# Attention pipeline regrouped into pairs of units, with a fourth probability buffer and a new PSUM order across the tensor, scalar and vector engines

A Trainium2 kernel in raw Bass, reviewed for correctness before it was run.

## The reference

~~~python
import jax
import jax.numpy as jnp
from jax import lax
import numpy as np
D_MODEL = 1024
BATCH = 1
SEQ = 256
DEPTH = 2
GRID_W = 64
CTX_LEN = 256
EPS = 1e-6
FOURIER_GROUPS = 4
FOURIER_GW = D_MODEL // 16
FOURIER_W = FOURIER_GROUPS * FOURIER_GW
CONV_W = D_MODEL // 4
CONV_K = 31
POOL_WINDOWS = (2, 4, 8, 16)
POOL_GW = D_MODEL // 16
POOL_W = len(POOL_WINDOWS) * POOL_GW
HEAD_DIM = 64
N_HEADS = D_MODEL // 128
N_KV_HEADS = N_HEADS // 4
Q_PER_KV = N_HEADS // N_KV_HEADS
Q_W = N_HEADS * HEAD_DIM
KV_W = N_KV_HEADS * HEAD_DIM
ROPE_THETA = 10000.0
Q_BLOCK = 128
N_BRANCH = 4
OFF_F = 0
OFF_C = OFF_F + FOURIER_W
OFF_P = OFF_C + 2 * CONV_W
OFF_Q = OFF_P + POOL_W
OFF_K = OFF_Q + Q_W
OFF_V = OFF_K + KV_W
OFF_G = OFF_V + KV_W
IN_W = OFF_G + N_BRANCH * D_MODEL
D_FF = ((8 * D_MODEL // 3 + 127) // 128) * 128
N_EXPERTS = 8
TOP_K = 2
D_FF_EXPERT = 7 * D_MODEL // 2
N_DENSE = (DEPTH + 1) // 2
N_MOE = DEPTH // 2
kernel_name = 'hybrid_parallel_fnet_conformer_pool_gqa_moe_dit'
def rmsnorm(x, g):
    xf = x.astype(jnp.float32)
    y = xf * lax.rsqrt(jnp.mean(xf * xf, axis=-1, keepdims=True) + EPS)
    return (y * g.astype(jnp.float32)).astype(x.dtype)
def modulation(cond, w_mod, b_mod):
    m = jax.nn.silu(cond) @ w_mod + b_mod
    return jnp.split(m, 6, axis=-1)
def axial_rope_tables(rows):
    n_freq = HEAD_DIM // 4
    freqs = ROPE_THETA ** (-jnp.arange(n_freq, dtype=jnp.float32) / n_freq)
    row = jnp.repeat(jnp.arange(rows, dtype=jnp.float32), GRID_W)
    col = jnp.tile(jnp.arange(GRID_W, dtype=jnp.float32), rows)
    ang_r = row[:, None] * freqs
    ang_c = col[:, None] * freqs
    return (jnp.cos(ang_r), jnp.sin(ang_r), jnp.cos(ang_c), jnp.sin(ang_c))
def _rotate_half(xh, cos, sin):
    x1, x2 = jnp.split(xh, 2, axis=-1)
    cos = cos[None, :, None, :]
    sin = sin[None, :, None, :]
    return jnp.concatenate([x1 * cos - x2 * sin, x1 * sin + x2 * cos], axis=-1)
def apply_axial_rope(x, rope):
    cos_r, sin_r, cos_c, sin_c = rope
    xf = x.astype(jnp.float32)
    half = HEAD_DIM // 2
    out = jnp.concatenate([_rotate_half(xf[..., :half], cos_r, sin_r),
                           _rotate_half(xf[..., half:], cos_c, sin_c)], axis=-1)
    return out.astype(x.dtype)
def q_heads(proj, q_norm_g):
    b, l = proj.shape[0], proj.shape[1]
    return rmsnorm(proj[..., OFF_Q:OFF_K].reshape(b, l, N_HEADS, HEAD_DIM), q_norm_g)
def kv_heads(proj_kv, k_norm_g):
    b, l = proj_kv.shape[0], proj_kv.shape[1]
    k = rmsnorm(proj_kv[..., :KV_W].reshape(b, l, N_KV_HEADS, HEAD_DIM), k_norm_g)
    v = proj_kv[..., KV_W:].reshape(b, l, N_KV_HEADS, HEAD_DIM)
    return k, v
def gqa_attend(qg, k, v):
    s = jnp.einsum('bqkgd,bskd->bkgqs', qg, k).astype(jnp.float32) * (HEAD_DIM ** -0.5)
    p = jax.nn.softmax(s, axis=-1).astype(v.dtype)
    return jnp.einsum('bkgqs,bskd->bqkgd', p, v)
def latent_attention(q, k_all, v_all):
    b, l = q.shape[0], q.shape[1]
    n_blocks = l // Q_BLOCK
    qb = q.reshape(b, n_blocks, Q_BLOCK, N_KV_HEADS, Q_PER_KV, HEAD_DIM).transpose(1, 0, 2, 3, 4, 5)
    ob = lax.map(lambda q_blk: gqa_attend(q_blk, k_all, v_all), qb)
    return ob.transpose(1, 0, 2, 3, 4, 5).reshape(b, l, Q_W)
def fourier_mix(u):
    b, l = u.shape[0], u.shape[1]
    ug = u.astype(jnp.float32).reshape(b, l, FOURIER_GROUPS, FOURIER_GW)
    f = jnp.fft.fft2(ug, axes=(1, 3), norm='ortho').real
    return f.reshape(b, l, FOURIER_W).astype(u.dtype)
def conv_module(u, conv_dw, conv_b, conv_norm_g):
    a, gate = jnp.split(u, 2, axis=-1)
    y = a * jax.nn.sigmoid(gate)
    y = lax.conv_general_dilated(
        y, conv_dw[:, None, :].astype(y.dtype), window_strides=(1,),
        padding=((CONV_K // 2, CONV_K // 2),),
        dimension_numbers=('NWC', 'WIO', 'NWC'), feature_group_count=CONV_W) + conv_b
    return jax.nn.silu(rmsnorm(y, conv_norm_g))
def pool_mix(u, pool_w, pool_scale):
    b, l = u.shape[0], u.shape[1]
    t = jnp.arange(l)
    uf = u.astype(jnp.float32)
    outs = []
    for i, w in enumerate(POOL_WINDOWS):
        xg = uf[..., i * POOL_GW:(i + 1) * POOL_GW]
        csum = jnp.concatenate([jnp.zeros((b, 1, POOL_GW), jnp.float32), jnp.cumsum(xg, axis=1)], axis=1)
        lo = jnp.clip(t - w // 2, 0, l)
        hi = jnp.clip(t + w // 2, 0, l)
        mean = (csum[:, hi] - csum[:, lo]) / (hi - lo).astype(jnp.float32)[None, :, None]
        outs.append(mean - xg)
    y = jnp.stack(outs, axis=2)
    y = jnp.einsum('blgc,gcd->blgd', y, pool_w.astype(jnp.float32)).reshape(b, l, POOL_W)
    return (y * pool_scale.astype(jnp.float32)).astype(u.dtype)
def merge_branches(proj, attn, lp):
    f = fourier_mix(proj[..., OFF_F:OFF_C]) @ lp['w_br_fourier']
    cv = conv_module(proj[..., OFF_C:OFF_P], lp['conv_dw'], lp['conv_b'], lp['conv_norm_g']) @ lp['w_br_conv']
    pl = pool_mix(proj[..., OFF_P:OFF_Q], lp['pool_w'], lp['pool_scale']) @ lp['w_br_pool']
    at = attn @ lp['w_br_attn']
    merged = sum(jax.nn.sigmoid(proj[..., OFF_G + i * D_MODEL:OFF_G + (i + 1) * D_MODEL]) * br
                 for i, br in enumerate((f, cv, pl, at)))
    return merged @ lp['w_out']
def swiglu(h, w1, w3, w2):
    return (jax.nn.silu(h @ w1) * (h @ w3)) @ w2
def moe_swiglu(h, router, w1, w3, w2):
    logits = (h @ router).astype(jnp.float32)
    top_v, top_i = lax.top_k(logits, TOP_K)
    wts = jax.nn.softmax(top_v, axis=-1)
    comb = jnp.sum(jax.nn.one_hot(top_i, N_EXPERTS, dtype=jnp.float32) * wts[..., None], axis=-2)
    return sum(comb[..., e:e + 1].astype(h.dtype) * swiglu(h, w1[e], w3[e], w2[e])
               for e in range(N_EXPERTS))
def channel_mixer(h, layer, ffn_w1, ffn_w3, ffn_w2, moe_router, moe_w1, moe_w3, moe_w2):
    j = layer // 2
    if layer % 2 == 0:
        return swiglu(h, ffn_w1[j], ffn_w3[j], ffn_w2[j])
    return moe_swiglu(h, moe_router[j], moe_w1[j], moe_w3[j], moe_w2[j])
def _normal(key, shape, scale):
    return jax.random.normal(key, shape, jnp.float32) * scale
def setup_inputs(seed: int = 0) -> dict:
    key = jax.random.key(seed)
    ks = jax.random.split(key, 28)
    L, D = DEPTH, D_MODEL
    return {
        'x': _normal(ks[0], (BATCH, SEQ, D), 1.0),
        'c': _normal(ks[1], (BATCH, D), 1.0),
        'ctx': _normal(ks[2], (BATCH, CTX_LEN, D), 1.0),
        'c_ctx': _normal(ks[3], (D,), 1.0),
        'w_mod': _normal(ks[4], (L, D, 6 * D), D ** -0.5),
        'b_mod': _normal(ks[5], (L, 6 * D), 0.02),
        'norm1_g': 1.0 + _normal(ks[6], (L, D), 0.02),
        'norm2_g': 1.0 + _normal(ks[7], (L, D), 0.02),
        'w_in': _normal(ks[8], (L, D, IN_W), D ** -0.5),
        'w_br_fourier': _normal(ks[9], (L, FOURIER_W, D), FOURIER_W ** -0.5),
        'conv_dw': _normal(ks[10], (L, CONV_K, CONV_W), CONV_K ** -0.5),
        'conv_b': _normal(ks[11], (L, CONV_W), 0.02),
        'conv_norm_g': 1.0 + _normal(ks[12], (L, CONV_W), 0.02),
        'w_br_conv': _normal(ks[13], (L, CONV_W, D), CONV_W ** -0.5),
        'pool_w': _normal(ks[14], (L, len(POOL_WINDOWS), POOL_GW, POOL_GW), POOL_GW ** -0.5),
        'pool_scale': 1.0 + _normal(ks[15], (L, POOL_W), 0.02),
        'w_br_pool': _normal(ks[16], (L, POOL_W, D), POOL_W ** -0.5),
        'q_norm_g': 1.0 + _normal(ks[17], (L, HEAD_DIM), 0.02),
        'k_norm_g': 1.0 + _normal(ks[18], (L, HEAD_DIM), 0.02),
        'w_br_attn': _normal(ks[19], (L, Q_W, D), Q_W ** -0.5),
        'w_out': _normal(ks[20], (L, D, D), D ** -0.5),
        'ffn_w1': _normal(ks[21], (N_DENSE, D, D_FF), D ** -0.5),
        'ffn_w3': _normal(ks[22], (N_DENSE, D, D_FF), D ** -0.5),
        'ffn_w2': _normal(ks[23], (N_DENSE, D_FF, D), D_FF ** -0.5),
        'moe_router': _normal(ks[24], (N_MOE, D, N_EXPERTS), D ** -0.5),
        'moe_w1': _normal(ks[25], (N_MOE, N_EXPERTS, D, D_FF_EXPERT), D ** -0.5),
        'moe_w3': _normal(ks[26], (N_MOE, N_EXPERTS, D, D_FF_EXPERT), D ** -0.5),
        'moe_w2': _normal(ks[27], (N_MOE, N_EXPERTS, D_FF_EXPERT, D), D_FF_EXPERT ** -0.5),
    }
def reference(x, c, ctx, c_ctx, w_mod, b_mod, norm1_g, norm2_g, w_in, w_br_fourier, conv_dw, conv_b,
              conv_norm_g, w_br_conv, pool_w, pool_scale, w_br_pool, q_norm_g, k_norm_g, w_br_attn, w_out,
              ffn_w1, ffn_w3, ffn_w2, moe_router, moe_w1, moe_w3, moe_w2):
    rows = x.shape[1] // GRID_W
    rope = axial_rope_tables(rows)
    xc = ctx
    for layer in range(DEPTH):
        lp = {
            'w_br_fourier': w_br_fourier[layer], 'conv_dw': conv_dw[layer], 'conv_b': conv_b[layer],
            'conv_norm_g': conv_norm_g[layer], 'w_br_conv': w_br_conv[layer], 'pool_w': pool_w[layer],
            'pool_scale': pool_scale[layer], 'w_br_pool': w_br_pool[layer], 'w_br_attn': w_br_attn[layer],
            'w_out': w_out[layer],
        }
        is_last = layer == DEPTH - 1
        w_in_l = w_in[layer]
        sh1, sc1, g1, sh2, sc2, g2 = [m[:, None, :] for m in modulation(c, w_mod[layer], b_mod[layer])]
        csh1, csc1, cg1, csh2, csc2, cg2 = modulation(c_ctx, w_mod[layer], b_mod[layer])
        hc = rmsnorm(xc, norm1_g[layer]) * (1 + csc1) + csh1
        if is_last:
            kc, vc = kv_heads(hc @ w_in_l[:, OFF_K:OFF_G], k_norm_g[layer])
        else:
            proj_c = hc @ w_in_l
            kc, vc = kv_heads(proj_c[..., OFF_K:OFF_G], k_norm_g[layer])
            qc = q_heads(proj_c, q_norm_g[layer])
            bc, lc = qc.shape[0], qc.shape[1]
            attn_c = gqa_attend(qc.reshape(bc, lc, N_KV_HEADS, Q_PER_KV, HEAD_DIM), kc, vc).reshape(bc, lc, Q_W)
        h = rmsnorm(x, norm1_g[layer]) * (1 + sc1) + sh1
        proj = h @ w_in_l
        q = apply_axial_rope(q_heads(proj, q_norm_g[layer]), rope)
        k, v = kv_heads(proj[..., OFF_K:OFF_G], k_norm_g[layer])
        k = apply_axial_rope(k, rope)
        attn = latent_attention(q, jnp.concatenate([k, kc], axis=1), jnp.concatenate([v, vc], axis=1))
        x = x + g1 * merge_branches(proj, attn, lp)
        h2 = rmsnorm(x, norm2_g[layer]) * (1 + sc2) + sh2
        x = x + g2 * channel_mixer(h2, layer, ffn_w1, ffn_w3, ffn_w2, moe_router, moe_w1, moe_w3, moe_w2)
        if not is_last:
            xc = xc + cg1 * merge_branches(proj_c, attn_c, lp)
            hc2 = rmsnorm(xc, norm2_g[layer]) * (1 + csc2) + csh2
            xc = xc + cg2 * channel_mixer(hc2, layer, ffn_w1, ffn_w3, ffn_w2, moe_router, moe_w1, moe_w3, moe_w2)
    return x
_drawn_inputs = setup_inputs
def setup_inputs(seed=0):
    import zlib
    import numpy as np
    out = dict(_drawn_inputs(seed))
    spreads = {}
    factors = {'norm1_g': 3.011,
     'conv_b': 4.17,
     'conv_norm_g': 4.052,
     'q_norm_g': 5.44,
     'k_norm_g': 3.236,
     'norm2_g': 2.821}
    for name, (base, spread) in spreads.items():
        noise = np.random.default_rng([zlib.crc32(name.encode()), seed]).standard_normal(out[name].shape)
        drawn = base * np.exp(spread * noise) if base else spread * noise
        out[name] = jnp.asarray(drawn.astype(out[name].dtype))
    for name, factor in factors.items():
        out[name] = (out[name] * factor).astype(out[name].dtype)
    return out
~~~

## The kernel before

This version passed the check below.

Parts that the change does not touch are left out, as marked.

~~~python
from contextlib import ExitStack
import numpy as np
import concourse.bass as bass
from concourse import mybir
F32 = mybir.dt.float32
F32R = mybir.dt.float32r
I32 = mybir.dt.int32
ALU = mybir.AluOpType
ACT = mybir.ActivationFunctionType
AX = mybir.AxisListType.X
P = 128
DEPTH, D, LAT, CTX = 2, 1024, 256, 256
T = LAT + CTX
KD = D // P
GRID_W = 64
EPS = 1e-6
HD = 64
NH, NKV = 8, 2
CONV_K = 31
HALO = CONV_K // 2
PADT = LAT + 2 * HALO
WINDOWS = (2, 4, 8, 16)
F_TILES = 2816 // P
E, FE_TILES = 8, 3584 // P
SLOTS = P
BRANCH_ORDER = (0, 2, 3, 1)
BRANCH_K = (2, 2, 2, 4)
BLOCK_KV, BLOCK_Q, BLOCK_FC, BLOCK_GP, BLOCK_BRANCH, BLOCK_OUT, N_BLOCKS = 0, 1, 3, 5, 7, 23, 27
BLOCK_LEN = [KD * 256] * BLOCK_BRANCH + [(KD + BRANCH_K[i]) * 256 for i in BRANCH_ORDER for _ in range(4)] \
    + [KD * 256] * 4
SLOT_LEN = max(BLOCK_LEN)
RING = 3
TILE_RING = 3
MOD_FIRST = 2 * KD
MOD_LATER = 6 * KD - MOD_FIRST
MOD_EXTRA = 4
MOD_RING = 2
MOE_UNROLL = 4
MOE_TURNS = FE_TILES // MOE_UNROLL
CHUNK = 3 * D
BEFORE = {"ffn_y_free": 1, "scatter_free": 1, "moe_up_full": 2, "moe_down_full": 4, "moe_split": 4, "sums_read": 1}
COLS = {}
_at = 0
for _name, _n in (("b_mod", 48), ("norm1", 8), ("norm2", 8), ("conv_b", 2), ("conv_g", 2), ("pool_scale", 2),
                  ("q_g", 1), ("k_g", 1), ("taps", 2 * CONV_K), ("pool_w", 2 * P)):
    COLS[_name] = (_at, _at + _n)
    _at += _n
VEC_LEN = _at
CONST = {}
_at = 0
for _name, _n in (("ones", P), ("eps", 1), ("ident", P), ("heads", P), ("rot", P), ("dup0", P), ("dup1", P), ("chan_cos", P),
                  ("chan_sin", P), ("pair", 2), ("below", P), ("iota", P), ("iota8", 8), ("seq", 2 * 512),
                  ("cos", LAT), ("sin", LAT)):
    CONST[_name] = (_at, _at + _n)
    _at += _n
CONST_LEN = _at
POOL_LEN = 2 * 2 * 512
LOGITS, EQUAL, FIRST, REST, SECOND, MASK, COMB, RANK, TOP, GAP, ODDS, WEIGHT = range(12)
LAG = 3
def attention_units(layer):
    return [(s, g, qt, j) for s in range(2 - layer) for g in range(NKV) for qt in range(2) for j in range(4)]
def psum_order(layer):
    streams = range(2 - layer)
    order = ["norm1", "k", "v"] + [f"q{t}" for t in range(4)]
    order += ["F0", "F1", "ca0", "ca1"]
    order += [f"heads{t}" for t in range(5)]
    order += ["cg0", "cg1", "P0", "P1", "vtok"]
    order += [f"rot{t}" for t in range(5)]
    order += [f"Y{s}{c}" for s in streams for c in range(2)] + [f"Z{s}{c}" for s in streams for c in range(2)]
    order += [f"f{s}{c}" for s in streams for c in range(2)] + [f"p{s}{c}" for s in streams for c in range(2)]
    order += ["dup0", "dup1"]
    n = len(attention_units(layer))
    for u in range(n + LAG + 1):
        if u < n:
            order.append(f"S{u}")
        if LAG <= u < n + LAG:
            order.append(f"T{u - LAG}")
        if u > LAG and (u - LAG - 1) % 4 == 3:
            order.append(f"V{(u - LAG - 1) // 4}")
    for i in BRANCH_ORDER:
        if i == 1:
            order.append("convnorm")
        for j in range(KD):
            order += [f"gate{i}{j}", f"branch{i}{j}"]
    order += [f"out{j}" for j in range(KD - 1)]
    return order + [f"out{KD - 1}", "norm2"]
TILES = [("k", BLOCK_KV, 0), ("v", BLOCK_KV, 1)] + [(f"q{t}", BLOCK_Q + t // 2, t % 2) for t in range(4)] \
    + [(name, BLOCK_FC + t // 2, t % 2) for t, name in enumerate(("F0", "F1", "ca0", "ca1"))] \
    + [(name, BLOCK_GP + t // 2, t % 2) for t, name in enumerate(("cg0", "cg1", "P0", "P1"))] \
    + [(f"gate{i}{j}", BLOCK_BRANCH + 4 * b + j // 2, j % 2) for b, i in enumerate(BRANCH_ORDER) for j in range(KD)]
H_BEFORE = {(0, "norm1"): 0, (0, "norm2"): 2 * KD, (1, "norm1"): 4 * KD, (1, "norm2"): 6 * KD}
NORMS = list(H_BEFORE)
LAST_GATE = TILES[-1][0]
TILE_NO = {name: n for n, (name, _, _) in enumerate(TILES)}
def build(nc, xT_in, consts_in, pool_in, vec_in, cond_in, rows_in, router_in, first_in, mod_in, attn_in, ffn13_in, ffn2_in, moe_in, out):
    with ExitStack() as ctx:
        def sb(name, shape, dt=F32):
            return ctx.enter_context(nc.sbuf_tensor(name, shape, dt))
        sems = {}
        def S(name):
            if name not in sems:
                sems[name] = ctx.enter_context(nc.semaphore(name))
# ... lines 103 to 106 left out
        top = [0]
        def at(name, shape, off=None, dt=F32, parts=P):
            n = int(np.prod(shape))
            if off is None:
                off = top[0]
                top[0] += (n + 7) // 8 * 8
# ... lines 113 to 120 left out
        modT = at("modT", [DEPTH, 48, 2])
        scale = at("scale", [2, KD, 2])
        msum = at("mod_sums", [2, 2, 2])
        stat = at("stat", [4, 4])
        R = at("R", [16, 2, E])
        over_f = at("over_f", [1])
# ... lines 127 to 129 left out
        W = at("W", [MOE_UNROLL * CHUNK])
# ... lines 131 to 135 left out
        chunk = [W[:, u * CHUNK:(u + 1) * CHUNK] for u in range(MOE_UNROLL)]
        root = at("root", [T])
        rstd_at = top[0]
        rstd = at("rstd", [T])
# ... lines 140 to 152 left out
        qk = at("qk", [5, T])
        csq = qk[:, 0:2, :]
        kdup_at = top[0]
        kdup = at("kdup", [NKV, T])
        poolm0 = at("pool_windows0", [2, T], kdup_at)
        conv = at("conv", [2, T], kdup_at)
        vtok = at("vtok", [4, P])
        prob_at = top[0]
        prob = at("prob", [3, T])
        sq = at("sq", [2, T], prob_at)
        vch = at("vch", [T], prob_at)
        poolm = (poolm0, at("pool_windows1", [2, T], prob_at + T))
        ypad = at("ypad", [2, 2, PADT])
        fT = at("fT", [2, T])
        plT = at("plT", [2, T])
        attnT_at = top[0]
        attnT = at("attnT", [4, T])
        Xf = at("Xf", [2, T], attnT_at)
        Xp = at("Xp", [2, T], attnT_at + 2 * T)
        ht = at("ht", [4, LAT], attnT_at)
        nsq = sg
        top[0] = shared
        shift0 = at("shift_tiles", [KD, D])
        crow = at("cond_rows", [D + 2 * P], parts=2)
        scale0 = at("scale_tiles", [KD, KD, P], region)
        top[0] = after_h
        f13s = [[at(f"f13_{part}{s}", [2, KD, P], dt=F32R) for part in ("high", "low")] for s in range(2)]
        f2h = at("f2_high", [2, D], dt=F32R)
        f2l = at("f2_low", [2, D], dt=F32R)
        fsil = at("fsil", [2, T])
        fprod = at("fprod", [2, T])
        fah = at("fact_high", [2, T], dt=F32R)
        fal = at("fact_low", [2, T], dt=F32R)
        top[0] = shared
        Pm = at("Pm", [2, (E + 1) * SLOTS])
        PwT = at("PwT", [E * LAT])
        htok = at("htok", [2, D])
        ysum = at("ysum", [D])
        hgh = at("gathered_high", [KD, SLOTS], dt=F32R)
        hgl = at("gathered_low", [KD, SLOTS], dt=F32R)
        msil = at("msil", [2, SLOTS])
        mprod = at("mprod", [2, P])
        mah = at("mact_high", [2, SLOTS], dt=F32R)
# ... lines 196 to 203 left out
        banks = [ctx.enter_context(nc.psum_tensor(f"bank{b}", [P, 512], F32)) for b in range(8)]
# ... lines 205 to 212 left out
        for layer in range(DEPTH):
            for name in psum_order(layer):
                use[layer, name] = (len(use) % 8, len(use) // 8)
        uses_to = [len(psum_order(0)), len(use)]
        def filled(eng, layer, name):
            b, k = use[layer, name]
# ... lines 219 to 238 left out
        def _(sp):
# ... lines 240 to 250 left out
            for layer in range(DEPTH):
                if layer:
                    sp.wait_ge(S("ffn_low_ready"), 3 * F_TILES // 2)
                for idx in range(N_BLOCKS):
# ... lines 255 to 262 left out
                    elif last >= 0:
                        tiles = [t for t, (_, b, _) in enumerate(TILES) if b == last]
                        sp.wait_ge(S("tile_low_ready"), layer * len(TILES) + tiles[-1] + 1)
                    sp.dma_start(slots[s][:, 0:n], attn_in[layer, idx, :, 0:n]).then_inc(S(f"block_in{s}"), 16)
                    if layer == 0 and idx == 1:
                        sp.dma_start(const[:, early:], consts_in[:, early:]).then_inc(S("const_in"), 16)
                        sp.dma_start(router[:, :, :], router_in).then_inc(S("router_in"), 16)
# ... lines 270 to 315 left out
        def _(pe):
# ... lines 317 to 329 left out
            def sum_squares(layer, name, n):
                ni = NORMS.index((layer, name))
                b = opened(layer, name)
                pe.wait_ge(S("square_used"), (ni + 1) * (KD - 1))
                mm(b[:, 0:n], C("ones"), root[:, 0:n], start=True, stop=False)
                pe.wait_ge(S("square_ready"), (ni + 1) * KD)
                done(layer, name, mm(b[:, 0:n], C("ones"), nsq[:, 1, 0:n], start=False, stop=True))
# ... lines 337 to 351 left out
                        sum_squares(0, "norm1", T)
                last.then_inc(S("mod_scale_full"), 1)
                pe.wait_ge(S("mod_scale_read"), 1)
            def attention(layer):
                units = attention_units(layer)
                read(pe, layer, "vtok")
                read(pe, layer, "dup1")
                def scores(u):
                    s, g, qt, j = units[u]
                    h = 4 * g + j
                    half = slice(64 * (h % 2), 64 * (h % 2) + 64)
                    a, z = (0, T) if s == 0 else (LAT, T)
                    q0 = s * LAT + qt * P
                    b = opened(layer, f"S{u}")
                    done(layer, f"S{u}", mm(b[:, 0:z - a], qk[half, 1 + h // 2, q0:q0 + P], kdup[half, g, a:z],
                                            start=True, stop=True))
                def turned(u):
                    s = units[u][0]
                    nxt("prob_ready")
                    b = opened(layer, f"T{u}")
                    for c in range(4 - 2 * s):
                        last = pe.transpose(b[:, c * P:(c + 1) * P], prob[:, u % 3, c * P:(c + 1) * P], C("ident"))
                    done(layer, f"T{u}", last)
                def values(v):
                    s, g, qt, _ = units[4 * v]
                    for u in range(4 * v, 4 * v + 4):
                        read(pe, layer, f"T{u}")
                    b = opened(layer, f"V{v}")
                    n = 4 - 2 * s
                    for half in range(2):
                        for c in range(n):
                            last = mm(b[64 * half:64 * half + 64, 0:256], vtok[:, 2 * s + c, 64 * g:64 * g + 64],
                                      pT[:, v % 2, c, half::2, :], start=c == 0, stop=c == n - 1)
                    done(layer, f"V{v}", last)
                for u in range(len(units) + LAG + 1):
                    if u < len(units):
                        scores(u)
                    if LAG <= u < len(units) + LAG:
                        turned(u - LAG)
                    if u > LAG and (u - LAG - 1) % 4 == 3:
                        values((u - LAG - 1) // 4)
            def attention_half(layer):
                N = T if layer == 0 else LAT
                streams = range(2 - layer)
                last_stream = 1 - layer
                if layer:
                    sum_squares(layer, "norm1", T)
                def project(name, n=N):
                    t = layer * len(TILES) + TILE_NO[name]
                    r = t % TILE_RING
                    pe.wait_ge(S("tile_low_ready"), t + 1)
                    b = opened(layer, name)
                    for k in range(KD):
                        mm(b[:, 0:n], wh[:, r, k, :], hh[:, k, 0:n], start=k == 0, stop=False)
                        mm(b[:, 0:n], wh[:, r, k, :], hl[:, k, 0:n], start=False, stop=False)
                        last = mm(b[:, 0:n], wl[:, r, k, :], hh[:, k, 0:n], start=False, stop=k == KD - 1)
                    done(layer, name, last)
                pair = [(TILE_NO[name] + layer * len(TILES), opened(layer, name)) for name in ("k", "v")]
                for t, _ in pair:
                    pe.wait_ge(S("tile_low_ready"), t + 1)
                for k in range(KD):
                    pe.wait_ge(S("h_ready"), H_BEFORE[layer, "norm1"] + 2 * (k + 1))
# ... lines 414 to 432 left out
                for c in range(4):
                    last = pe.transpose(b[:, c * P:(c + 1) * P], vch[:, c * P:(c + 1) * P], C("ident"))
                done(layer, "vtok", last)
                for t in range(5):
# ... lines 437 to 479 left out
                for bi, i in enumerate(BRANCH_ORDER):
# ... lines 481 to 487 left out
                    for j in range(KD):
# ... lines 489 to 493 left out
                        if j == 0:
# ... lines 495 to 498 left out
                            elif i == 3:
                                read(pe, layer, f"V{len(attention_units(layer)) // 4 - 1}")
                            else:
                                nxt("conv_ready", 2)
# ... lines 503 to 516 left out
                for b in range(8):
                    pe.wait_ge(S(f"bank_free{b}"), len(range(b, uses_to[layer], 8)))
            modulation()
            pe.wait_ge(S("vec_in"), 16)
# ... lines 521 to 586 left out
            def experts(n):
# ... lines 588 to 590 left out
                gather(0)
                def turn_weighted(half):
                    if half == 0:
                        pe.wait_ge(S("weighted_ready"), n + 1)
                    else:
                        pe.wait_ge(S("turned_read"), 4 * n + 2)
                    for r in range(2 * half, 2 * half + 2):
# ... lines 598 to 600 left out
                        last.then_inc(S("turned_full"), 1)
                def scatter(e, half):
                    if half == 0:
                        pe.wait_ge(S("sums_read"), e + (n * E + 2))
# ... lines 605 to 611 left out
                def expert(e, first=False):
                    m0 = e * FE_TILES + n * E * FE_TILES
                    def up(m, u):
# ... lines 615 to 620 left out
                        last.then_inc(S("moe_up_full"), 1)
                    def turned(m, u):
                        pe.wait_ge(S("moe_product"), m + 1)
                        pe.transpose(banks[2 + u % 2][:, 0:SLOTS], mprod[:, u % 2, :], C("ident")).then_inc(S("moe_turned"), 1)
                    def down(m, u, start=False, stop=False):
                        pe.wait_ge(S("moe_act_low"), m + 1)
# ... lines 627 to 661 left out
                    gather(e * SLOTS + SLOTS)
                    turned(m - 1, 3)
                    down(m - 2, 2)
                    down(m - 1, 3, stop=True)
# ... lines 666 to 668 left out
                pe.wait_ge(S("gathered_low"), (n + 1) * 2 * (E + 1))
                for half in range(2):
                    scatter(E - 1, half)
                pe.wait_ge(S("scatter_free"), 4 * E * (n + 1) + 1)
            experts(0)
# ... lines 674 to 678 left out
        def _(act):
# ... lines 680 to 695 left out
            def squares(layer, name, n):
                for k in range(KD):
                    if layer == 0 and name == "norm2":
                        if k == 4:
                            filled(act, layer, LAST_GATE)
# ... lines 701 to 711 left out
            def norm(layer, name, n):
                if layer or name == "norm2":
                    squares(layer, name, n)
                b = filled(act, layer, name)
                fn(root[:, 0:n], b[:, 0:n], ACT.Sqrt, bias=C("eps"), scale=1.0 / D).then_inc(free(layer, name), 1)
                shift = 0 if name == "norm1" else 3 * KD
                for k in range(KD):
                    for s in range(n // LAT):
                        nxt("h_scaled")
                        bias = modT[:, layer, shift + k, s:s + 1]
                        if layer and name == "norm2":
                            fn(hT[:, k, :], hT[:, k, :], ACT.Identity, bias=bias).then_inc(S("h_ready"), 1)
                        else:
                            fn(hh[:, k, s * LAT:(s + 1) * LAT], ht[:, (2 * k + s) % 4, :], ACT.Identity, bias=bias) \
                                .then_inc(S("h_high_ready"), 1)
            def split(layer, n):
                if n >= len(TILES):
                    return
                _, idx, col = TILES[n]
                s, use0 = block_at(layer, idx)
                act.wait_ge(S(f"block_in{s}"), 16 * (use0 + 1))
                if n >= TILE_RING:
                    filled(act, layer, TILES[n - TILE_RING][0])
                fn(wh[:, (layer * len(TILES) + n) % TILE_RING], raw_tile(layer, idx, col), ACT.Copy).then_inc(S("tile_high_ready"), 1)
            def attention_half(layer):
                N = T if layer == 0 else LAT
# ... lines 738 to 748 left out
                for t in range(5):
                    n = T if t == 0 else N
                    b = filled(act, layer, f"heads{t}")
                    fn(hsq[:, t, 0:n], b[:, 0:n], ACT.Sqrt, bias=C("eps"), scale=1.0 / HD) \
                        .then_inc(free(layer, f"heads{t}"), 1)
                for c in range(2):
                    b = filled(act, layer, f"cg{c}")
                    fn(sg[:, c, 0:N], b[:, 0:N], ACT.Sigmoid).then_inc(free(layer, f"cg{c}"), 1)
                    split(layer, TILE_NO[f"cg{c}"] + TILE_RING)
                for c in range(2):
                    split(layer, TILE_NO[f"P{c}"] + TILE_RING)
                units = attention_units(layer)
                def keep_turned(u):
                    s, g, qt, j = units[u]
                    n = 4 - 2 * s
                    v = u // 4
                    if j == 0 and v >= 2:
                        filled(act, layer, f"V{v - 2}")
                    b = filled(act, layer, f"T{u}")
                    fn(pT[:, v % 2, 0:n, j, :], b[:, 0:n * P].rearrange("p (c q) -> p c q", q=P), ACT.Copy) \
                        .then_inc(free(layer, f"T{u}"), 1)
                for u in range(len(units) + LAG):
                    if u >= LAG:
                        keep_turned(u - LAG)
                    if u < len(units):
                        n = T if units[u][0] == 0 else CTX
                        nxt("negmax_ready")
                        b = filled(act, layer, f"S{u}")
                        fn(prob[:, u % 3, 0:n], b[:, 0:n], ACT.Exp, bias=stat[:, u % 4, 0:1], scale=HD ** -0.5,
                           accum_out=stat[:, u % 4, 1:2]).then_inc(free(layer, f"S{u}"), 1)
                step = 0
                for i in BRANCH_ORDER:
                    if i == 1:
                        act.wait_ge(S("conv_summed"), layer + 1)
                        for c in range(2):
                            fn(csq[:, c, 0:N], conv[:, c, 0:N], ACT.Square).then_inc(S("conv_square_ready"), 1)
                        b = filled(act, layer, "convnorm")
                        fn(root[:, 0:N], b[:, 0:N], ACT.Sqrt, bias=C("eps"), scale=1.0 / 256) \
                            .then_inc(free(layer, "convnorm"), 1)
                        for c in range(2):
                            nxt("conv_normed")
                            fn(conv[:, c, 0:N], conv[:, c, 0:N], ACT.Silu).then_inc(S("conv_ready"), 1)
                    for j in range(KD):
                        if step == 0:
                            act.wait_ge(S("conv_gated"), 2 * layer + 2)
                        if step >= 2:
                            pi, pj = BRANCH_ORDER[(step - 2) // KD], (step - 2) % KD
                            read(act, layer, f"branch{pi}{pj}")
                        b = filled(act, layer, f"gate{i}{j}")
                        fn(sg[:, step % 2, 0:N], b[:, 0:N], ACT.Sigmoid).then_inc(free(layer, f"gate{i}{j}"), 1)
                        split(layer, TILE_NO[f"gate{i}{j}"] + TILE_RING)
                        step += 1
# ... lines 801 to 824 left out
            act.wait_ge(S("gap_ready"), 1)
            fn(R[:, ODDS, 0, 0:2], R[:, GAP, 0, 0:2], ACT.Exp).then_inc(S("odds_ready"), 1)
            def chunk_high(m, u, turn):
                act.wait_ge(S(f"chunk_in{u}"), turn * 16 + 16)
# ... lines 829 to 837 left out
            def experts(n):
                def keep_weighted(half):
                    for r in range(2 * half, 2 * half + 2):
                        act.wait_ge(S("turned_full"), n * 4 + r + 1)
                        fn(PwT[:, r * 512:(r + 1) * 512], banks[6 + r % 2][:, :], ACT.Copy).then_inc(S("turned_read"), 1)
# ... lines 843 to 849 left out
                def expert(e, first=False):
# ... lines 851 to 858 left out
                    for u in range(MOE_UNROLL):
                        chunk_high(m0 + (u + 1), (u + 1) % 4, turn0 + (u + 1) // 4)
                        if u == 1 and not first:
                            sums(e - 1)
                        silu(m0 + u, u)
                        if u:
                            act_high(m0 + (u - 1), u - 1)
                        if u == 3 and first:
                            keep_weighted(0)
                            keep_weighted(1)
# ... lines 869 to 886 left out
        def _(dve):
# ... lines 888 to 946 left out
            def norm(layer, name, n):
# ... lines 948 to 952 left out
                def low(s, k):
                    nxt("h_high_ready")
                    a = slice(s * LAT, (s + 1) * LAT)
                    stt(out=hl[:, k, a], in0=ht[:, (2 * k + s) % 4, :], scalar=modT[:, layer, shift + k, s:s + 1],
                        in1=hh[:, k, a].bitcast(F32), op0=ALU.add, op1=ALU.subtract).then_inc(S("h_ready"), 1)
                for m, (s, k) in enumerate(units):
                    if m >= 2 and not whole:
                        low(*units[m - 2])
                        if m >= 4:
                            dve.wait_ge(S("h_ready"), nxt.seen["h_high_ready"] - 2)
                    stt(out=hT[:, k, :] if whole else ht[:, (2 * k + s) % 4, :], in0=xT[:, k, s * LAT:(s + 1) * LAT],
                        scalar=scale[:, int(name == "norm2"), k, s:s + 1], in1=rstd[:, s * LAT:(s + 1) * LAT],
                        op0=ALU.mult, op1=ALU.mult).then_inc(S("h_scaled"), 1)
                if not whole:
                    for s, k in units[-2:]:
                        low(s, k)
            def split(layer, n):
                if n >= len(TILES):
                    return
                _, idx, col = TILES[n]
                nxt("tile_high_ready")
                r = (layer * len(TILES) + n) % TILE_RING
                tt(wl[:, r], raw_tile(layer, idx, col), wh[:, r].bitcast(F32), ALU.subtract).then_inc(S("tile_low_ready"), 1)
            def attention_half(layer):
                N = T if layer == 0 else LAT
                ns = 2 - layer
                units = attention_units(layer)
                for n in range(TILE_RING):
                    split(layer, n)
                norm(layer, "norm1", T)
                step(dve.memset(ypad[:, :, :, :], 0.0))
                for name in ("k", "v", "q0", "q1", "q2", "q3", "F0", "F1", "ca0", "ca1"):
# ... lines 985 to 994 left out
                    split(layer, TILE_NO[name] + TILE_RING)
                    if layer == 0 and TILE_NO[name] >= 2:
                        mod_tile(TILE_NO[name] - 2)
                for t in range(5):
# ... lines 999 to 1001 left out
                    stt(out=qk[:, t, 0:n], in0=qk[:, t, 0:n], scalar=V(layer, "k_g" if t == 0 else "q_g"),
                        in1=hsq[:, t, 0:n], op0=ALU.mult, op1=ALU.mult).then_inc(S("head_normed"), 1)
                for c in range(2):
                    read(dve, layer, f"ca{c}")
                    read(dve, layer, f"cg{c}")
                    y = ypad[:, c, 0:ns, HALO:HALO + LAT]
                    tt(y, y, sg[:, c, 0:N].rearrange("p (s t) -> p s t", t=LAT), ALU.mult).then_inc(S("conv_gated"), 1)
                    split(layer, TILE_NO[f"cg{c}"] + TILE_RING)
                for c in range(2):
# ... lines 1011 to 1017 left out
                cos = C("cos").unsqueeze(1).broadcast_to([P, 5, LAT])
                step(tt(hsq[:, :, 0:LAT], qk[:, :, 0:LAT], cos, ALU.mult))
                for t in range(5):
                    b = filled(dve, layer, f"rot{t}")
                    tt(hsq[:, t, LAT:T], b[:, 0:LAT], C("sin"), ALU.mult).then_inc(free(layer, f"rot{t}"), 1)
                for t in range(5):
                    read(dve, layer, f"rot{t}")
# ... lines 1025 to 1038 left out
                        dve.tensor_copy(fT[:, c, s * LAT:(s + 1) * LAT], b[:, 0:LAT]).then_inc(free(layer, f"f{s}{c}"), 1)
                for s in range(ns):
                    for c in range(2):
                        b = filled(dve, layer, f"p{s}{c}")
                        w = V(layer, "pool_scale")[:, c:c + 1]
                        for h in range(2):
                            part = slice(64 * h, 64 * h + 64)
                            last = ts(plT[part, c, s * LAT:(s + 1) * LAT], b[part, h * LAT:(h + 1) * LAT], w[part], None, ALU.mult)
                        last.then_inc(free(layer, f"p{s}{c}"), 1)
                for g in range(NKV):
                    b = filled(dve, layer, f"dup{g}")
                    dve.tensor_copy(kdup[:, g, :], b[:, :]).then_inc(free(layer, f"dup{g}"), 1)
                def maximum(u):
                    n = T if units[u][0] == 0 else CTX
                    b = filled(dve, layer, f"S{u}")
                    step(dve.tensor_reduce(stat[:, u % 4, 3:4], b[:, 0:n], AX, ALU.max))
                    ts(stat[:, u % 4, 0:1], stat[:, u % 4, 3:4], -HD ** -0.5, None, ALU.mult).then_inc(S("negmax_ready"), 1)
                def normalise(u):
                    n = T if units[u][0] == 0 else CTX
                    read(dve, layer, f"S{u}")
                    step(dve.reciprocal(stat[:, u % 4, 2:3], stat[:, u % 4, 1:2]))
                    ts(prob[:, u % 3, 0:n], prob[:, u % 3, 0:n], stat[:, u % 4, 2:3], None, ALU.mult) \
                        .then_inc(S("prob_ready"), 1)
                def keep_values(v):
                    s, g, qt, _ = units[4 * v]
                    b = filled(dve, layer, f"V{v}")
                    q0 = s * LAT + qt * P
                    dve.tensor_copy(attnT[:, 2 * g:2 * g + 2, q0:q0 + P], b[:, 0:256].rearrange("p (c q) -> p c q", q=P)) \
                        .then_inc(free(layer, f"V{v}"), 1)
                for u in range(len(units) + LAG + 2):
                    if u < len(units):
                        maximum(u)
                    if 1 <= u <= len(units):
                        normalise(u - 1)
                    if u > LAG + 1 and (u - LAG - 2) % 4 == 3:
                        keep_values((u - LAG - 2) // 4)
                dve.wait_ge(S("conv_gated"), 2 * layer + 2)
                def tap(k, c):
                    src = ypad[:, c, 0:ns, k:k + LAT]
                    dst = conv[:, c, 0:N].rearrange("p (s t) -> p s t", t=LAT)
                    w = V(layer, "taps")[:, c * CONV_K + k:c * CONV_K + k + 1]
                    if k == 0:
                        step(ts(dst, src, w, V(layer, "conv_b")[:, c:c + 1], ALU.mult, ALU.add), lag=1)
                    else:
                        step(stt(out=dst, in0=src, scalar=w, in1=dst, op0=ALU.mult, op1=ALU.add), lag=1)
                taps = [(k, c) for k in range(CONV_K) for c in range(2)]
                for bi, i in enumerate(BRANCH_ORDER):
                    if i == 1:
                        read(dve, layer, "convnorm")
                        if layer == 0:
                            dve.wait_ge(S("mod_tile_used"), 3 * KD)
                        step(dve.reciprocal(rstd[:, 0:N], root[:, 0:N]))
                        for c in range(2):
                            stt(out=conv[:, c, 0:N], in0=conv[:, c, 0:N], scalar=V(layer, "conv_g")[:, c:c + 1],
                                in1=rstd[:, 0:N], op0=ALU.mult, op1=ALU.mult).then_inc(S("conv_normed"), 1)
                    for j in range(KD):
                        n = KD * bi + j
                        read(dve, layer, f"gate{i}{j}")
                        b = filled(dve, layer, f"branch{i}{j}")
                        if bi == 0:
                            tt(merged[:, j, 0:N], sg[:, n % 2, 0:N], b[:, 0:N], ALU.mult).then_inc(free(layer, f"branch{i}{j}"), 1)
                        else:
                            tt(sq[:, n % 2, 0:N], sg[:, n % 2, 0:N], b[:, 0:N], ALU.mult).then_inc(free(layer, f"branch{i}{j}"), 1)
                            read(dve, layer, f"branch{i}{j}")
                            add = tt(merged[:, j, 0:N], merged[:, j, 0:N], sq[:, n % 2, 0:N], ALU.add)
# ... lines 1104 to 1108 left out
                        if taps:
# ... lines 1110 to 1113 left out
                            if not taps:
                                dve.wait_ge(S("dve_own"), own[0])
                                dve.sem_inc(S("conv_summed"), 1)
                        if layer == 0 and n >= KD:
                            mod_tile(n)
                if layer == 0:
                    dve.wait_ge(S("mod_tile_used"), MOD_LATER)
                    gains(0, "norm2")
                for j in range(KD):
                    add_square(layer, "norm2", j - 1, N)
                    if layer == 0 and j == 6:
                        slice_low(0, 0)
                    if layer == 0 and 1 <= j <= MOD_EXTRA:
                        mod_tile(MOD_LATER + j - 1)
                    b = filled(dve, layer, f"out{j}")
                    for s in range(ns):
                        x = xT[:, j, s * LAT:(s + 1) * LAT]
                        last = stt(out=x, in0=b[:, s * LAT:(s + 1) * LAT], scalar=modT[:, layer, 2 * KD + j, s:s + 1], in1=x,
                                   op0=ALU.mult, op1=ALU.add)
                    last.then_inc(free(layer, f"out{j}"), 1)
                norm(layer, "norm2", N)
# ... lines 1135 to 1138 left out
            def mod_pair(i, pair):
# ... lines 1140 to 1147 left out
                ns = 2 - pair
                bias = vec[:, 1, bass.ds(a, 2)].unsqueeze(2).broadcast_to([P, 2, ns])
                tt(modT[:, 1, bass.ds(a, 2), 0:ns], msum[:, pair, :, 0:ns], bias, ALU.add).then_inc(S("mod_pair_kept"), 1)
            def turn(i, last):
                dve.wait_ge(S("ffn_high_ready"), 3 * i + 3)
                tt(f2l[:, :, :], f2, f2h[:, :, :].bitcast(F32), ALU.subtract).then_inc(S("ffn_low_ready"), 1)
                for s in range(2):
                    mod_pair(i, s)
                    dve.wait_ge(S("ffn_silu_ready"), i * 2 + (s + 1))
                    dve.wait_ge(S("ffn_up3_full"), i * 2 + (s + 1))
                    tt(fprod[:, s, :], fsil[:, s, :], banks[2 * s + 1][:, :], ALU.mult).then_inc(S("ffn_product_ready"), 1)
                    dve.wait_ge(S("ffn_act_high_ready"), i * 2 + (s + 1))
                    tt(fal[:, s, :], fprod[:, s, :], fah[:, s, :].bitcast(F32), ALU.subtract).then_inc(S("ffn_act_ready"), 1)
# ... lines 1161 to 1163 left out
                for d in range(KD):
# ... lines 1165 to 1167 left out
                    for s in range(2):
                        x = xT[:, d, s * LAT:(s + 1) * LAT]
                        last_ins = stt(out=x, in0=banks[4 + d % 4][:, s * LAT:(s + 1) * LAT],
                                       scalar=modT[:, 0, 5 * KD + d, s:s + 1], in1=x, op0=ALU.mult, op1=ALU.add)
                    last_ins.then_inc(S("ffn_y_free"), 1)
            slice_low(1, 0)
# ... lines 1174 to 1228 left out
            def experts(n):
# ... lines 1230 to 1242 left out
                def select_rest():
# ... lines 1244 to 1247 left out
                    last.then_inc(S("weighted_ready"), 1)
                def update(e, half):
                    if half == 0:
                        dve.wait_ge(S("scatter_free"), e * 4 + (n * 4 * E + 1))
# ... lines 1252 to 1259 left out
                def expert(e, first=False):
                    m0 = e * FE_TILES + n * E * FE_TILES
                    def product(m, u):
                        dve.wait_ge(S("moe_silu"), m + 1)
                        tt(mprod[:, u % 2, :], msil[:, u % 2, :], banks[u % 2][:, P:2 * P], ALU.mult).then_inc(S("moe_product"), 1)
                    def act_low(m, u):
                        dve.wait_ge(S("moe_act_high"), m + 1)
# ... lines 1267 to 1295 left out
def constants():
# ... lines 1297 to 1316 left out
    put("pair", np.tile(np.eye(2), (2, 1)))
    put("below", (i[:, None] < i[None, :]).astype(float))
    put("iota", np.tile(i[None, :], (P, 1)))
    put("iota8", np.tile(E - np.arange(E)[None, :], (P, 1)))
# ... lines 1321 to 1346 left out
def layout(a):
# ... lines 1348 to 1351 left out
    for l in range(DEPTH):
# ... lines 1353 to 1360 left out
        put("q_g", np.tile(a["q_norm_g"][l], 2)[:, None])
        put("k_g", np.tile(a["k_norm_g"][l], 2)[:, None])
# ... lines 1363 to 1415 left out
def kernel(**inputs):
# ... lines 1417 to 1420 left out
    args = [nc.dram_tensor(f"in_{name}", v.shape, mybir.dt.from_np(v.dtype), kind="ExternalInput").ap() for name, v in arrays.items()]
    out = nc.dram_tensor("outT", (P, KD, LAT), F32, kind="ExternalOutput").ap()
# ... lines 1423 to 1426 left out
~~~

## The change

The attention stage is rescheduled so that PE issues score matmuls and probability transposes two units at a time, which gives longer runs of tensor work between waits. A fourth probability buffer is gained by lending the idle `root` tile to the ring as `probs[3]`, so that exponentials can run further ahead of the transposes. The scalar engine evacuates transposes in pairs around its exponentials. The value matmuls alternate between the two 64-partition halves so that neighbouring matmuls use different column groups.

~~~diff
--- before.py
+++ after.py
@@ -55,9 +55,8 @@
     _at += _n
 CONST_LEN = _at
 POOL_LEN = 2 * 2 * 512
 LOGITS, EQUAL, FIRST, REST, SECOND, MASK, COMB, RANK, TOP, GAP, ODDS, WEIGHT = range(12)
-LAG = 3
 def attention_units(layer):
     return [(s, g, qt, j) for s in range(2 - layer) for g in range(NKV) for qt in range(2) for j in range(4)]
 def psum_order(layer):
     streams = range(2 - layer)
@@ -69,15 +68,13 @@
     order += [f"Y{s}{c}" for s in streams for c in range(2)] + [f"Z{s}{c}" for s in streams for c in range(2)]
     order += [f"f{s}{c}" for s in streams for c in range(2)] + [f"p{s}{c}" for s in streams for c in range(2)]
     order += ["dup0", "dup1"]
     n = len(attention_units(layer))
-    for u in range(n + LAG + 1):
-        if u < n:
-            order.append(f"S{u}")
-        if LAG <= u < n + LAG:
-            order.append(f"T{u - LAG}")
-        if u > LAG and (u - LAG - 1) % 4 == 3:
-            order.append(f"V{(u - LAG - 1) // 4}")
+    for p in range(n // 2 + 2):
+        order += [f"S{u}" for u in (2 * p, 2 * p + 1) if u < n]
+        order += [f"T{u}" for u in (2 * p - 3, 2 * p - 2) if 0 <= u < n]
+        if p >= 3 and p % 2:
+            order.append(f"V{(p - 3) // 2}")
     for i in BRANCH_ORDER:
         if i == 1:
             order.append("convnorm")
         for j in range(KD):
@@ -170,8 +167,9 @@
         Xf = at("Xf", [2, T], attnT_at)
         Xp = at("Xp", [2, T], attnT_at + 2 * T)
         ht = at("ht", [4, LAT], attnT_at)
         nsq = sg
+        probs = [prob[:, 0], prob[:, 1], prob[:, 2], root]
         top[0] = shared
         shift0 = at("shift_tiles", [KD, D])
         crow = at("cond_rows", [D + 2 * P], parts=2)
         scale0 = at("scale_tiles", [KD, KD, P], region)
@@ -369,28 +367,31 @@
                     s = units[u][0]
                     nxt("prob_ready")
                     b = opened(layer, f"T{u}")
                     for c in range(4 - 2 * s):
-                        last = pe.transpose(b[:, c * P:(c + 1) * P], prob[:, u % 3, c * P:(c + 1) * P], C("ident"))
+                        last = pe.transpose(b[:, c * P:(c + 1) * P], probs[u % 4][:, c * P:(c + 1) * P], C("ident"))
                     done(layer, f"T{u}", last)
                 def values(v):
                     s, g, qt, _ = units[4 * v]
                     for u in range(4 * v, 4 * v + 4):
                         read(pe, layer, f"T{u}")
                     b = opened(layer, f"V{v}")
                     n = 4 - 2 * s
-                    for half in range(2):
-                        for c in range(n):
+                    for c in range(n):
+                        for half in range(2):
                             last = mm(b[64 * half:64 * half + 64, 0:256], vtok[:, 2 * s + c, 64 * g:64 * g + 64],
                                       pT[:, v % 2, c, half::2, :], start=c == 0, stop=c == n - 1)
                     done(layer, f"V{v}", last)
-                for u in range(len(units) + LAG + 1):
-                    if u < len(units):
-                        scores(u)
-                    if LAG <= u < len(units) + LAG:
-                        turned(u - LAG)
-                    if u > LAG and (u - LAG - 1) % 4 == 3:
-                        values((u - LAG - 1) // 4)
+                n = len(units)
+                for p in range(n // 2 + 2):
+                    if 2 * p < n:
+                        scores(2 * p)
+                        scores(2 * p + 1)
+                    for u in (2 * p - 3, 2 * p - 2):
+                        if 0 <= u < n:
+                            turned(u)
+                    if p >= 3 and p % 2:
+                        values((p - 3) // 2)
             def attention_half(layer):
                 N = T if layer == 0 else LAT
                 streams = range(2 - layer)
                 last_stream = 1 - layer
@@ -766,17 +767,19 @@
                         filled(act, layer, f"V{v - 2}")
                     b = filled(act, layer, f"T{u}")
                     fn(pT[:, v % 2, 0:n, j, :], b[:, 0:n * P].rearrange("p (c q) -> p c q", q=P), ACT.Copy) \
                         .then_inc(free(layer, f"T{u}"), 1)
-                for u in range(len(units) + LAG):
-                    if u >= LAG:
-                        keep_turned(u - LAG)
+                for u in range(len(units) + 3):
+                    if u % 2 and u >= 4:
+                        keep_turned(u - 4)
                     if u < len(units):
                         n = T if units[u][0] == 0 else CTX
                         nxt("negmax_ready")
                         b = filled(act, layer, f"S{u}")
-                        fn(prob[:, u % 3, 0:n], b[:, 0:n], ACT.Exp, bias=stat[:, u % 4, 0:1], scale=HD ** -0.5,
+                        fn(probs[u % 4][:, 0:n], b[:, 0:n], ACT.Exp, bias=stat[:, u % 4, 0:1], scale=HD ** -0.5,
                            accum_out=stat[:, u % 4, 1:2]).then_inc(free(layer, f"S{u}"), 1)
+                    if u % 2 and u >= 3:
+                        keep_turned(u - 3)
                 step = 0
                 for i in BRANCH_ORDER:
                     if i == 1:
                         act.wait_ge(S("conv_summed"), layer + 1)
@@ -1056,23 +1059,23 @@
                 def normalise(u):
                     n = T if units[u][0] == 0 else CTX
                     read(dve, layer, f"S{u}")
                     step(dve.reciprocal(stat[:, u % 4, 2:3], stat[:, u % 4, 1:2]))
-                    ts(prob[:, u % 3, 0:n], prob[:, u % 3, 0:n], stat[:, u % 4, 2:3], None, ALU.mult) \
+                    ts(probs[u % 4][:, 0:n], probs[u % 4][:, 0:n], stat[:, u % 4, 2:3], None, ALU.mult) \
                         .then_inc(S("prob_ready"), 1)
                 def keep_values(v):
                     s, g, qt, _ = units[4 * v]
                     b = filled(dve, layer, f"V{v}")
                     q0 = s * LAT + qt * P
                     dve.tensor_copy(attnT[:, 2 * g:2 * g + 2, q0:q0 + P], b[:, 0:256].rearrange("p (c q) -> p c q", q=P)) \
                         .then_inc(free(layer, f"V{v}"), 1)
-                for u in range(len(units) + LAG + 2):
+                for u in range(len(units) + 5):
                     if u < len(units):
                         maximum(u)
                     if 1 <= u <= len(units):
                         normalise(u - 1)
-                    if u > LAG + 1 and (u - LAG - 2) % 4 == 3:
-                        keep_values((u - LAG - 2) // 4)
+                    if u >= 8 and u % 4 == 0:
+                        keep_values((u - 8) // 4)
                 dve.wait_ge(S("conv_gated"), 2 * layer + 2)
                 def tap(k, c):
                     src = ypad[:, c, 0:ns, k:k + LAT]
                     dst = conv[:, c, 0:N].rearrange("p (s t) -> p s t", t=LAT)
~~~

## The check

The check is the build for the chip, then a run in the instruction-level simulator with its race detector on. The run must end, and the outputs must be finite and agree with the reference within bounds. The ways it can end:

A. it passes
B. a data race: two accesses to the same memory (SBUF, PSUM or DRAM) that nothing orders, a PSUM bank conflict among them
C. a semaphore race: a wait that different increments can meet, or an increment or clear that is not ordered with a wait and can change what the wait sees
D. deadlock or hang: instructions wait on each other for ever, whether the build finds the cycle, the simulator stops, or the run times out
E. NaN or inf turns up in an output or on the way
F. wrong values: finite, but they differ from the reference by more than the check allows
G. a read of memory that was never written or still holds another tile's data, or an access out of bounds
H. the build refuses the kernel: no space, an operand or instruction that the hardware rules do not allow, or a check of the builder such as low-precision accumulation
I. the chip stops the program with an error

## The review, before the run

Take n = `len(units)`: 32 in layer 0 and 16 in layer 1. Three engine loops and `psum_order` must agree.

**PE against `psum_order`.** Both run p from 0 to n/2+1. Each step takes S(2p) and S(2p+1), then T(2p-3) and T(2p-2) where in range, then V((p-3)//2) for odd p ≥ 3. With n = 32 the tail is p=15: S30 S31 T27 T28 V6; p=16: T29 T30; p=17: T31 V7. All 32 T and all 8 V appear, in the same order on both sides. Safe.

**DVE.** `range(len(units) + 5)` reaches u = 36. `keep_values((u - 8) // 4)` at u = 8, 12, …, 36 gives V0 to V7. `maximum` and `normalise` cover 0 to 31. Safe.

**Probability ring.** Exp(u) overwrites what T(u-4) read.
- For odd u, `keep_turned(u - 4)` runs just before the exponential.
- For even u, T(u-4) was kept at the end of iteration u-1.
- `keep_turned` waits on `filled(act, layer, f"T{u}")`, so the PE read is ordered before the overwrite.

**`root` as the fourth buffer.** Its norm1 readers include the PE sum, finished before ACT passes `filled` for the norm, and the norm's later use on DVE. That DVE work precedes the `negmax_ready` increment that ACT awaits before Exp(3). The next visible use is convnorm, after attention. No race appears.

**`stat` ring.** Slot u%4 is rewritten by `maximum(u)` after `normalise(u-4)`, which did `read(dve, layer, f"S{u}")` for its own unit. Safe.

**Value matmuls.** With `c` outside and `half` inside, two accumulation groups are open in one bank. They cover partitions 0–63 and 64–127, which are different quadrants. The Trainium skill's PSUM page says a start clears written-bits only in the quadrants it writes. Safe.

**Mid-loop bank reuse.** In attention-local order, T7 (20) follows T4 (12), which is kept at ACT u=7. T8 (21) follows V0 (13), which is kept at DVE u=8. Neither closes a cycle.

**ACT loop bounds: the place that deserves the least trust.** The loop is `for u in range(len(units) + 3)`, so u ends at n+2. Evacuation happens only on odd u: `keep_turned(u - 4)` for u ≥ 4 and `keep_turned(u - 3)` for u ≥ 3.
- u=3: T0
- u=5: T1, T2
- u=31: T27, T28
- u=33: T29, T30
- u=34: even, nothing

T31 needs u = 35, which the range excludes. One more trip would also call `keep_turned(32)`, past the end of `units`, so the second call needs a guard as well. The old loop used the same range but called `keep_turned(u - LAG)` on every u, so it reached n-1. No drain call follows: the next line is `step = 0`. Layer 1 has the same gap, with u=17 keeping T13 and T14 and T15 never kept.

**Consequence.** The only release of T31's bank is `.then_inc(free(layer, f"T{u}"), 1)` inside `keep_turned`. At p=17 PE transposes T31, then enters `values(7)`, which does `read(pe, layer, f"T{u}")` for u = 28 to 31. The release for T31 never comes. No later user of that bank can supply the count, because PE itself must open that use first.

PE stops there, in layer 0. DVE stops at u=36 in `keep_values(7)`, waiting for V7. ACT leaves its loop and stops by `filled` on the first gate, which PE never computes. SP is then starved in turn.

Nothing earlier looks able to fail first. The shapes of `probs[u % 4]` match, the PSUM order agrees, and the missing pT block is never consumed because the read blocks. The hang precedes any wrong value.

Chances: A 2, B 1, C 1, D 94, E 0, F 1, G 0, H 1, I 0.

Forecast: D.

## The result

The version deadlocked.

~~~text
DeadlockException: Deadlock detected!
simulate(): machine quiescent with 7 timeline(s) still parked — deadlock:
  core 0 I-1445: parked on SemWait { wait: SyncWait { sync_type: semaphore, id: 162, ant_name: Some("bank_free2"), wait_mode: sem_ge_imm, wait_value: Some(15), wait_reg: None }, receive_overhead_ns: 12 }
  core 0 I-170: parked on SemWait { wait: SyncWait { sync_type: semaphore, id: 129, ant_name: Some("bank_full7"), wait_mode: sem_ge_imm, wait_value: Some(15), wait_reg: None }, receive_overhead_ns: 0 }
  core 0 I-429: parked on SemWait { wait: SyncWait { sync_type: semaphore, id: 151, ant_name: Some("mod_tile_used"), wait_mode: sem_ge_imm, wait_value: Some(9), wait_reg: None }, receive_overhead_ns: 8 }
  core 0 I-6309: parked on SemWait { wait: SyncWait { sync_type: semaphore, id: 132, ant_name: Some("bank_full4"), wait_mode: sem_ge_imm, wait_value: Some(15), wait_reg: None }, receive_overhead_ns: 8 }
  core 0 I-6311: parked on DeviceAcquire { device: Engine { engine: Activation, component: WAIT_STAGE }, role: OTHER, parts: DeviceParts { mask: 65535, mode: 0 } }
  core 0 I-8235: parked on SemWait { wait: SyncWait { sync_type: semaphore, id: 130, ant_name: Some("bank_full3"), wait_mode: sem_ge_imm, wait_value: Some(15), wait_reg: None }, receive_overhead_ns: 7 }
  core 0 I-8238: parked on DeviceAcquire { device: Engine { engine: DVE, component: WAIT_STAGE }, role: OTHER, parts: DeviceParts { mask: 65535, mode: 0 } }
  Core 0: PE waits for ACT, ACT waits for PE.
  The program has branches, so an instruction said to be still to come may never run.
  Core 0: PE is stuck at I-1445 (EventSemaphore, just before kernel.py:381): bank_free2 (Sem162) is 14 and must be >= 15. ACT I-6326 (Activation, kernel.py:801) would add 1, but comes 11 instructions after I-6309, where ACT is stuck; 26 more instructions would add to it.
  Core 0: ACT is stuck at I-6309 (Activation, kernel.py:801): bank_full4 (Sem132) is 14 and must be >= 15. PE I-1476 (Matmult, kernel.py:408) would add 1, but comes 29 instructions after I-1445, where PE is stuck; 27 more instructions would add to it.
  Core 0: PL is stuck at I-429 (DMACopy, kernel.py:312): mod_tile_used (Sem151) is 8 and must be >= 9. DVE I-10500 (ISA, kernel.py:911) would add 1, but comes 68 instructions after I-8235, where DVE is stuck; 35 more instructions would add to it.
  Core 0: DVE is stuck at I-8235 (TensorCopy, kernel.py:1069): bank_full3 (Sem130) is 14 and must be >= 15. PE I-1449 (Matmult, kernel.py:381) would add 1, but comes 4 instructions after I-1445, where PE is stuck; 27 more instructions would add to it.
[cut]
~~~

## The repair

A later version passed the same check. Against the failing version:

~~~diff
--- before.py
+++ after.py
@@ -762,28 +762,28 @@
                 def keep_turned(u):
                     s, g, qt, j = units[u]
                     n = 4 - 2 * s
                     v = u // 4
                     if j == 0 and v >= 2:
                         filled(act, layer, f"V{v - 2}")
                     b = filled(act, layer, f"T{u}")
                     fn(pT[:, v % 2, 0:n, j, :], b[:, 0:n * P].rearrange("p (c q) -> p c q", q=P), ACT.Copy) \
                         .then_inc(free(layer, f"T{u}"), 1)
-                for u in range(len(units) + 3):
+                for u in range(len(units) + 4):
                     if u % 2 and u >= 4:
                         keep_turned(u - 4)
                     if u < len(units):
                         n = T if units[u][0] == 0 else CTX
                         nxt("negmax_ready")
                         b = filled(act, layer, f"S{u}")
                         fn(probs[u % 4][:, 0:n], b[:, 0:n], ACT.Exp, bias=stat[:, u % 4, 0:1], scale=HD ** -0.5,
                            accum_out=stat[:, u % 4, 1:2]).then_inc(free(layer, f"S{u}"), 1)
-                    if u % 2 and u >= 3:
+                    if u % 2 and 3 <= u < len(units) + 3:
                         keep_turned(u - 3)
                 step = 0
                 for i in BRANCH_ORDER:
                     if i == 1:
                         act.wait_ge(S("conv_summed"), layer + 1)
                         for c in range(2):
                             fn(csq[:, c, 0:N], conv[:, c, 0:N], ACT.Square).then_inc(S("conv_square_ready"), 1)
                         b = filled(act, layer, "convnorm")
                         fn(root[:, 0:N], b[:, 0:N], ACT.Sqrt, bias=C("eps"), scale=1.0 / 256) \
~~~

## Which parts matter

Each of these was run through the same check:

- only the part of the repair at lines 771 to 771 (from `for u in range(len(units) + 3):`) of the failing version: was refused by the build ("IndexError: list index out of range /   line 679, in build: @blk.scalar /   line 806, in _: attention_half(0)")
- only the part of the repair at lines 780 to 780 (from `if u % 2 and u >= 3:`) of the failing version: deadlocked, as before

## Why

**The fault.** The scalar engine's new evacuation loop stops one trip early. It is `for u in range(len(units) + 3):`, and both evacuation calls run only on odd u: `if u % 2 and u >= 4:` keeps T(u-4), and `if u % 2 and u >= 3:` keeps T(u-3).

In layer 0 there are 32 units, so u runs from 0 to 34. The last odd value, u=33, keeps T29 and T30. T31 would be kept by `keep_turned(u - 4)` at u=35, which the range excludes. The old loop had a bound of the same size, but it called `keep_turned(u - LAG)` on every trip from u=3, so u=34 kept T31. The bound stayed while the mapping from trip to unit changed.

**The arithmetic of the message.** By `psum_order`, 44 PSUM uses precede attention in layer 0. Attention adds 32 S, 32 T and 8 V, which are uses 44 to 115. With the count starting at 0:

- T31 is use 114: bank 2, the fifteenth use of that bank.
- V7 is use 115: bank 3, the fifteenth use of that bank.
- The first gate is use 116: bank 4, the fifteenth use of that bank.

These match three of the five parked semaphore waits: `bank_free2` stands at 14 and must reach 15, `bank_full3` must reach 15, and `bank_full4` must reach 15.

**The order of events.** In its last trip, p=17, PE transposes T31 and enters `values(7)`. There `read(pe, layer, f"T{u}")` waits for the release of T31. Only `.then_inc(free(layer, f"T{u}"), 1)` inside `keep_turned` would give it, and that call is never emitted.

PE parks just before the V7 matmuls. The increment to `bank_full3` comes four instructions later; with two chunks and two halves, V7 has exactly four matmuls. DVE, in `keep_values(7)`, waits for it. ACT has left its loop and waits at the first gate, whose matmuls come after `values(7)` in PE's code.

The tool names ACT I-6326 at line 801 as the instruction that would raise `bank_free2`. That is a gate's release of a later use of bank 2. The printed PE/ACT cycle therefore runs through a stand-in; the increment that was meant is absent from the program.

**The repair.** `range(len(units) + 4)` adds trip u=35, whose first call keeps T31. That trip would also call `keep_turned(32)`, and `units[32]` does not exist. The run of this part alone was refused with `IndexError: list index out of range`.

The guard `3 <= u < len(units) + 3` suppresses that second call. Alone it changes nothing, because u never exceeds 34 in the shorter range, and that run deadlocked as before. Both lines are needed, and they cure the fault: the missing copy into `pT` and its release now happen. Removing PE's wait instead (not run) would let V7 use a `pT` slice that T31 never filled.

Nothing else in the change had to be altered: the pairing, `probs`, the PSUM order and the half/chunk swap all stand in the version that passed.

**Not settled.** Layer 1 has the same gap by count (T15, at u=19), but the failing run never got there. The printed text does not say which engine holds I-170. The bodies of `read`, `free` and `opened` are left out; the matching numbers support the reading of them used here.

## On a chip

It would hang on a chip too: PE would wait on a semaphore count that no instruction able to run can supply. This rests on the code, and on the Trainium skill's page "Debugging Trainium Hangs", which lists unsatisfiable semaphore waits among the causes of hangs.

## The review in hindsight

The review was right, in letter and in cause. The deciding step was listing the last trips of ACT's loop, ending in "u=34: even, nothing", and asking which trip keeps T31. It then checked that no later call drains T31 and that no later use of the bank could supply the count, "because PE itself must open that use first". The tool bears this out: the stand-in increment, I-6326, comes after the instruction where ACT is stuck.

It also foresaw that one more trip "would also call `keep_turned(32)`, past the end of `units`, so the second call needs a guard as well". The run of the range line alone failed in exactly that way. The stopping places it gave for PE, DVE and ACT agree with the parked instructions.

One small gap: "SP is then starved in turn" is asserted without a line of code, and the printed part of the message does not name SP.

## What to carry to other kernels

When a software pipeline is regrouped so that a step runs only on some trips, recompute the loop bound from the last item and write out the final trips for each engine; a bound that was right for one item per trip can drop the last one. Check each added drain trip against every call in the body, since a longer range can push another index past the end. In a deadlock report, check whether the increment that the tool names belongs to the use being waited for or to a later use of the same bank, because the intended increment may be missing altogether.
